# A change to a kernel

A Trainium2 kernel in raw Bass. Each change is traced through the code before it is run; then its result is given, and at the end why.

## The inputs

From the reference program:

~~~python
D_MODEL = 1024
BATCH = 1
SEQ = 512
DEPTH = 1
CHUNK = 64
HEAD_DIM = 64
N_HEADS_FOX = 8
N_HEADS_CHUNK = 8
WIDTH_FOX = N_HEADS_FOX * HEAD_DIM
WIDTH_CHUNK = N_HEADS_CHUNK * HEAD_DIM
LEFT_CHUNKS = 8
BAND_CHUNKS = LEFT_CHUNKS + 1
REL_CLIP = 128
Q_BLOCK = 128
D_FF = 2816
CONV_WIDTH = 3
LN_EPS = 1e-5
N_MOD = 6
PROJ_SIZES = (WIDTH_FOX, WIDTH_FOX, WIDTH_FOX, N_HEADS_FOX,
              WIDTH_CHUNK, WIDTH_CHUNK, WIDTH_CHUNK, D_MODEL, D_MODEL)
PROJ_COLS = sum(PROJ_SIZES)
DEPTH_2 = 2
N_MIXERS = 2
N_META = 16
N_HEADS = 16
QK_NOPE_DIM = 64
QK_ROPE_DIM = 32
QK_HEAD_DIM = QK_NOPE_DIM + QK_ROPE_DIM
V_HEAD_DIM = 64
Q_LORA_RANK = 384
KV_LORA_RANK = 256
ROPE_THETA = 10000.0
POOL_WINDOWS = (2, 4, 8, 16)
N_POOL_GROUPS = len(POOL_WINDOWS)
POOL_GROUP_DIM = D_MODEL // N_POOL_GROUPS
NORM_EPS = 1e-6
N_MLA_LAYERS = len(range(0, DEPTH_2, N_MIXERS))
N_POOL_LAYERS = DEPTH_2 - N_MLA_LAYERS
_drawn_inputs = setup_inputs
def setup_inputs(seed=0):
    out = dict(first_inputs(seed))
    for name, value in second_inputs(seed + 1).items():
        if name != "x":
            out[name + "_2"] = value
    return out
def setup_inputs(seed=0):
    import zlib
    import numpy as np
    out = dict(_drawn_inputs(seed))
    spreads = {}
    factors = {'rel_bias': 2.98, 'conv_b': 5.038, 'b_ada': 2.886, 'ffn_conv_b_2': 5.217}
    for name, (base, spread) in spreads.items():
        noise = np.random.default_rng([zlib.crc32(name.encode()), seed]).standard_normal(out[name].shape)
        drawn = base * np.exp(spread * noise) if base else spread * noise
        out[name] = __import__('jax').numpy.asarray(drawn.astype(out[name].dtype))
    for name, factor in factors.items():
        out[name] = (out[name] * factor).astype(out[name].dtype)
    return out
~~~

## The kernel

This version passes the check below. Parts that the changes do not touch are left out, as marked.

~~~python
from contextlib import ExitStack
import concourse.bass as bass
from concourse import mybir
P = 128
D = 1024
KD = D // P
S1 = 512
META = 16
S2 = S1 + META
H1 = 8
H2 = 16
FF = 2816
# ... lines 13 to 29 left out
ds = bass.ds
# ... lines 31 to 61 left out
def tiles_in(name, k, before=None):
    return sum(1 for n, _, p in BATCH[name][:before] for j in range(n) if (p + j) % 4 == k)
# ... lines 64 to 69 left out
def free_before(name, batch, i, g=0):
    k = (BATCH[name][batch][2] + i) % 4
    return g * tiles_in(name, k) + (FREE0[name][k] + tiles_in(name, k, batch) + i // 4)
# ... lines 73 to 102 left out
ADA_PE = (5, 6, 7)
ADA_DVE = KD - len(ADA_PE)
LAST_DVE = 5
def program(nc, xT, meta, stream, ada, vecs, consts, rel, rope, yT):
    with ExitStack() as ctx:
        def sb(name, cols, dt=F32):
            return ctx.enter_context(nc.sbuf_tensor(name, [P, cols], dt))
# ... lines 110 to 119 left out
        RS = sb("RS", S2)
# ... lines 121 to 129 left out
        cond = sb("cond", 8)
        small = sb("small", 12)
        (lnw_r,) = region(("lnw_r", 2 * 8 * KD + WIDE1, F32R))
        lnw = sb("lnw", 2 * 8 * KD + WIDE1)
# ... lines 134 to 138 left out
        (ada1_w,) = region(("ada1_w", KD * D, F32))
        H_hi = sb("H_hi", KD * S2, F32R)
        H_lo = sb("H_lo", KD * S2, F32R)
        (_, QK, XC, ada_w, ada_acc) = region(
            ("shift", SHIFT, F32), ("QK", 16 * S1, F32), ("XC", KD * S2, F32), ("ada_w", KD * D, F32),
            ("ada_acc", D, F32))
# ... lines 145 to 166 left out
        z_all, band_w = region(("z_all", 5 * D, F32), ("band_w", 4 * P, F32))
# ... lines 168 to 176 left out
        cst_in, set_up, tab_in = sem("cst_in"), sem("set_up"), sem("tab_in")
        dve, act = sem("dve_step"), sem("act_step")
        ada_in = [sem(f"ada_in{i}") for i in range(KD)]
        def ada_rows_of(c, k):
            return (ada1_w if isinstance(c, int) and c == 1 else ada_w)[:, k * D:(k + 1) * D]
        def wait_ada(eng, c, k):
            if c == 1:
                eng.wait_ge(x_in[k], 32)
# ... lines 185 to 193 stand in the diff
            sem(s) for s in ("n_mean", "n_xc", "n_sq", "n_sq_used", "n_ln", "n_r0", "n_rs"))
        sq4_ok, sum4_ok = sem("sq4_ok"), sem("sum4_ok")
        xa_ok = sem("xa_ok")
        lnw_ok, meta_ok = sem("lnw_ok"), sem("meta_ok")
        t_ok, t_hi, h_ok = sem("t_ok"), sem("t_hi"), sem("h_ok")
        f_z, f_ln, f_ok = sem("f_z"), sem("f_ln"), sem("f_ok")
        q_ok = sem("q_ok")
        kr_ok, rope_hi, rope_lo = sem("kr_ok"), sem("rope_hi"), sem("rope_lo")
# ... lines 202 to 260 left out
        def lnw_of(l, j):
            return lnw[:, 64 * l:64 * l + 64].rearrange("p (k j) -> p j k", j=8)[:, j, :]
# ... lines 263 to 286 left out
        def wait_y1(eng, name, s, k):
            if k < 4:
                wait_out(eng, name, 0, k, 0)
            elif s == 0:
# ... lines 291 to 293 left out
        def band(g):
            return bands[:, g * BAND:(g + 1) * BAND] if g < 3 else lnw[:, 0:BAND]
        def band0(g):
            return lnw[:, BAND + 16 * g:BAND + 16 * g + 16]
        def front(g):
            return band_w[:, P * g:P * (g + 1)]
        def z_tile(i, m=None):
            return z_all[:, i * D:(i + 1) * D] if m is None else z_all[:, i * D + m * P:i * D + (m + 1) * P]
# ... lines 302 to 321 left out
        def v1(name, i):
            c = VEC[name]
            if isinstance(i, int):
                return vec[:, c + i:c + i + 1]
            return vec[:, ds(i + c, 1)]
        def wtile(t, slot, kk, m, cols=4):
            o = slot * BLK + (kk * cols + m) * P
# ... lines 329 to 335 left out
        def wait_tile(eng, name, bi, i, g=0):
# ... lines 337 to 343 left out
        def wait_out(eng, name, bi, i, g=0):
            eng.wait_ge(free[(BATCH[name][bi][2] + i) % 4], free_before(name, bi, i, g) + 2)
        def wait_half(eng, name, s, i):
# ... lines 347 to 349 left out
            elif name == "pool":
                eng.wait_ge(tail_ok[1], 6 + i + 1)
            elif m < 3:
# ... lines 353 to 363 left out
        class Chain:
            def __init__(self, eng, s):
                self.eng, self.s, self.base, self.k, self.g, self.per = eng, s, 0, 0, None, 0
            def done(self, ins):
                ins.then_inc(self.s, 1)
                self.k += 1
            def wait(self, back=0):
                n = self.base + self.k - back
                self.eng.wait_ge(self.s, n if self.g is None else self.g * self.per + n)
# ... lines 373 to 385 left out
        def head_raw(name, p, par):
            if name == "q":
                return Q2[:, ds(p * (2 * S2) + par * S2, S2)]
            return K2[64 * par:64 * par + 64, ds(p * S2, S2)]
# ... lines 390 to 402 left out
        def pt2(par, j, a, b):
            if j < 4:
                return PT2[:, (par * 4 + j) * S2 + a:(par * 4 + j) * S2 + b]
            return lnw[0:META, par * 72 + a - 456:par * 72 + b - 456]
        def o_psum2(par, late, sums=None):
            a, b = ((0, 256), (256, S2))[late]
            r = slice(0, P) if sums is None else slice(64 * (par ^ sums), 64 * (par ^ sums) + 64)
# ... lines 410 to 424 left out
        def q_raw1(p, i):
            o = (p // FOX1) * 8 + p % FOX1
            return QK[:, o * S1 + i * QB:o * S1 + (i + 1) * QB]
        def k_raw1(p):
            o = (p // FOX1) * 8 + 4 + p % FOX1
            return QK[:, o * S1:(o + 1) * S1]
        def k_part1(t, p):
            return t[:, (p % 2) * S1:(p % 2 + 1) * S1]
        def rel_part1(t, p, par=None):
            o = (p % 2) * 512 + (par or 0) * 256
            return t[:, o:o + (512 if par is None else 256)]
# ... lines 436 to 449 left out
        def o_psum1(par=None):
            if par is not None:
# ... lines 452 to 457 left out
        def o_turned1(i=None):
            return PS[:, 3, S1:2 * S1] if i is None else PS[:, 3, S1 + i * QB:S1 + (i + 1) * QB]
# ... lines 460 to 464 left out
        def _(sp):
            for k in range(KD):
                sp.dma_start(X[:, k * S2 + META:(k + 1) * S2], xT[k]).then_inc(x_in[k], 16)
            def load_w(n, slot, at=None):
                if at is None:
                    at = n if n > BLK0["forget"] else (n + 1) % (BLK0["forget"] + 1)
                sp.wait_ge(w_lo_ok, n + 1)
                sp.dma_start(w_raw[:, slot * BLK:(slot + 1) * BLK],
                             stream[ds(at, 1)].rearrange("a p c -> p (a c)")).then_inc(w_in[slot], 16)
            def load_ada(n, slot):
                if isinstance(n, int) and n < KD:
                    pass
                elif isinstance(n, int) and n < 2 * KD:
                    sp.wait_ge(x_in[slot], 16)
                    sp.dma_start(ada1_w[:, slot * D:(slot + 1) * D],
                                 ada[ds(n, 1)].rearrange("a p c -> p (a c)")).then_inc(x_in[slot], 16)
                    return
                elif isinstance(n, int) and n < 3 * KD:
# ... lines 483 to 485 left out
                    else:
                        sp.wait_ge(ada_used, c * ADA_DVE + k + 1)
                else:
                    sp.wait_ge(ada_used, n + (2 * ADA_DVE - 3 * KD + 1))
                sp.dma_start(ada_w[:, slot * D:(slot + 1) * D],
                             ada[ds(n, 1)].rearrange("a p c -> p (a c)")).then_inc(ada_in[slot], 16)
# ... lines 492 to 535 left out
        def _(pe):
# ... lines 537 to 539 left out
            def spans(T, name=None):
                return [(0, S1, 0)] if T == S1 else [(*half(s, name), COL2) for s in range(2)]
            def mm3(out, w_h, w_l, x_h, x_l, cuts, start, stop):
                last = None
                for i, (w, x) in enumerate(((w_l, x_h), (w_h, x_l), (w_h, x_h))):
                    for a, b, c0 in cuts:
                        last = pe.matmul(out[:, c0 + a:c0 + b], w, x[:, a:b], start=start and i == 0,
                                         stop=stop and i == 2)
# ... lines 548 to 554 stand in the diff
                    kk = kks[bi_] if isinstance(kks, tuple) else kks
                    pe.wait_ge(w_lo_ok, n + (b + 1 + RING))
                    for m in range(tiles):
                        if bi_ == 0:
                            begin(name, bi, m, g)
                            if place is not None:
                                place(m)
                        for k in range(kk):
                            kt = done + k
                            if m == 0 and h_ready is not None:
                                pe.wait_ge(h_ready[0], h_ready[1] + kt + 1)
                            xh, xl = x(kt)
                            last = mm3(PS[:, (BATCH[name][bi][2] + m) % 4, :], wtile(w_hi, slot, k, m, cols),
                                       wtile(w_lo, slot, k, m, cols), xh, xl, spans(T, name), bi_ == 0 and k == 0,
                                       bi_ == len(blocks) - 1 and k == kk - 1)
                        if bi_ == len(blocks) - 1 and m < tiles - 1:
# ... lines 571 to 577 stand in the diff
                    for k in range(n):
                        pe.wait_ge(ready[k], 16)
                        x = src(k)
                        for a, b, c0 in spans(T):
                            last = pe.matmul(PS[:, 1, c0 + a:c0 + b], ones[:, :], x[:, a:b],
                                             start=k == 0, stop=k == n - 1)
                    last.then_inc(n_mean, 1)
                if cnt_["norm"] and square_of is None:
                    pe.wait_ge(n_rs, cnt_["norm"])
                cnt_["norm"] += 1
                for k in range(n):
                    cnt_["sq"] += 1
                    pe.wait_ge(n_sq, cnt_["sq"])
                    for a, b, c0 in spans(T):
                        square = square_of(k) if square_of is not None else ht(work, k % (4 if mean else 2), T)
# ... lines 593 to 674 left out
            def attention2():
# ... lines 676 to 731 left out
                for p in range(pairs):
                    for t in range(U):
# ... lines 734 to 736 left out
                        elif p + 1 < pairs:
# ... lines 738 to 740 left out
                        elif p + par:
# ... lines 742 to 752 left out
                return last
            def ada_turn(c):
                first = isinstance(c, int) and c < 2
                if first:
                    pe.wait_ge(cond_ok, 1)
                    for i, k in enumerate(ADA_PE):
                        wait_ada(pe, c, k)
# ... lines 760 to 767 stand in the diff
            pe.wait_ge(vec_in, 16)
            pe.wait_ge(shift_ok, 2)
            pe.matmul(PS[:, 2, 512:512 + KD], ones[:, :], vec[:, VEC["ln1_b"]:VEC["ln1_b"] + KD], start=True, stop=True)\
              .then_inc(lnw_ok, 1)
# ... lines 772 to 778 stand in the diff
            pe.matmul(PS[:, 2, 512:512 + 2 * 64], ones[:, :], lnw[:, 0:2 * 64], start=True, stop=True).then_inc(lnw_ok, 1)
            with pe.Fori(0, 2) as g:
                for b in range(4):
                    slot = (BLK0["v"] + b) % RING
                    pe.wait_ge(w_lo_ok, g * 4 + (BLK0["v"] + b + 1 + RING))
                    for t in range(4):
                        if b == 0:
                            begin("v", 0, t, g)
# ... lines 787 to 804 left out
            with pe.Fori(0, 2) as g:
                n = g * 12 + BLK0["merge"]
                batch("merge", 0, g, n, range(0, 4), 4, 2, 4, hx(S1), S1)
                pe.wait_ge(o1_lo, FOX1)
                batch("merge", 1, g, n, range(4, 6), 4, 2, 4, ox("fox"), S1)
                batch("merge", 2, g, n, range(6, 10), 4, 2, 4, hx(S1), S1)
                pe.wait_ge(o1_lo, PAIRS1)
                batch("merge", 3, g, n, range(10, 12), 4, 2, 4, ox("chunk"), S1)
            def mgx(k):
                return mg_hi[:, k * S1:(k + 1) * S1], mg_lo[:, k * S1:(k + 1) * S1]
            batch("out", 0, 0, BLK0["out"], range(4), 4, 2, 4, mgx, S1, (ml_ok, 4))
# ... lines 816 to 819 left out
            def half_block(name, b, s, rows, k0, x, start, stop, begin_tile=None, told=0, teller=None, h_wait=None,
# ... lines 821 to 825 left out
                for m in range(4):
                    if begin_tile is not None:
                        begin_tile(m)
                    for k in range(rows):
                        if m == 0 and h_wait is not None:
                            h_wait(k0 + k)
                        xh, xl = x(k0 + k)
                        last = mm3(PS[:, m, :], wtile(w_h, slot, k, m), wtile(w_l, slot, k, m), xh, xl,
                                   [(*half(s, name), COL2)] if cuts is None else cuts, start and k == 0,
# ... lines 835 to 837 left out
                    if aside is not None:
                        aside(m)
                return last
            def last_pair(name, s, k0, x, h_wait, cuts=None):
# ... lines 842 to 848 left out
                for m in range(4):
                    for i in range(2):
                        for k in range(2):
# ... lines 852 to 855 left out
                            last = mm3(PS[:, m, :], wtile(h_w[i], at[i], k, m), wtile(l_w[i], at[i], k, m), xh, xl,
                                       [(*half(s, name), COL2)] if cuts is None else cuts, False, i == 1 and k == 1)
# ... lines 858 to 861 left out
            def sums_y(name, s, k0, k1):
                l = NORMS1[name]
                for k in range(k0, k1):
# ... lines 865 to 867 left out
                    for j in range(2):
                        o, w = 512 * s + WIDE1 * j, 64 * l + 8 * k
                        last = pe.matmul(PS[:, 0, o:o + WIDE1], tok1(X, k, s, j), lnw[:, w:w + WIDE1],
# ... lines 871 to 873 left out
            def sums_squares(name, s, k0, k1):
                l = NORMS1[name]
                for k in range(k0, k1):
                    pe.wait_ge(sq1_ok, tile1(l, s, k))
                    for j in range(2):
                        o, w = 512 * s + 2 * WIDE1 + WIDE1 * j, 64 * l + 8 * k + 4
                        last = pe.matmul(PS[:, 0, o:o + WIDE1], tok1(sqx, k, s, j), lnw[:, w:w + WIDE1],
# ... lines 881 to 883 left out
            def spread(name, s, i):
                l = NORMS1[name]
                pe.wait_ge(dg1_ok, 2 * value1(l, s, i))
                pe.matmul(spread1(i, s), ones[:, :], diag1(i, s), start=True, stop=True).then_inc(row1_ok, 1)
            def spread_means(name, s):
                spread(name, s, 0)
                if name == "out":
                    spread(name, s, 1)
            def spread_last(name, s):
                if name == "out":
                    spread(name, s, 3)
                spread(name, s, 4)
            def tail1(name, x, rows, ready):
# ... lines 897 to 914 left out
                def beside(b, m):
                    if b == 0 and m < 2:
                        sums_y(name, 0, 4 * m, 4 * m + 4)
                    elif b == 0 and m == 3:
                        spread_means(name, 0)
                    elif b == 1 and m == 3:
                        sums_squares(name, 0, 0, 4)
                    elif b == 2 and m == 0:
                        sums_squares(name, 0, 4, KD)
                    elif b == 2 and m == 3:
                        spread(name, 0, 2)
                for s in range(2):
                    done = r0
                    for i in range(4):
                        b = nb - 4 + i
                        last = half_block(name, nb + b, s, rows[b], done, x, b == 0, i == 3,
                                          begin_tile=(lambda m: begin(name, 0, m, 1)) if b == 0 else None,
                                          told=(4 - s) * (i == 3), teller=tl1_ok, h_wait=ready, cuts=[CUTS1[s]],
                                          aside=(lambda m: beside(i, m)) if s else None)
                        if s:
                            last.then_inc(w_used, 1)
# ... lines 936 to 951 stand in the diff
                        if s:
                            begin(name, 0, m, 0)
                    def h_wait(k):
                        pe.wait_ge(hh1_ok, tile1(l, s, k))
                    for b in range(2 if s else 4):
                        last = half_block(name, b, s, 2, 2 * b, x, b == 0, b == 3,
                                          begin_tile=begin_tile if b == 0 else None,
                                          h_wait=h_wait, cuts=None if cuts is None else [cuts[s]],
                                          aside=None if s else (lambda m: beside(b, m)))
                        if s:
# ... lines 962 to 969 stand in the diff
                j, n = TAIL_N[name], TAILS[name][1]
                bank_free(name, 0, s)
                if n == 4:
                    pe.wait_ge(sum4_ok, (1, 2, None, 3)[j])
                    pe.matmul(psum_half(0, s, name), ones[:, :], hf(RS, 0, s, name), start=True, stop=False)
                for m in range(n):
                    pe.wait_ge(sqm_ok[s], TAIL0[name] + m + 1)
                    last = pe.matmul(psum_half(0, s, name), ones[:, :], hf(work if n == 4 else sqx, m, s, name),
# ... lines 978 to 1005 left out
            def sum_x_squares(name, s, tiles=range(KD)):
                for k in tiles:
# ... lines 1008 to 1045 left out
            def head(name, before, s, h_base):
                def h_wait(k):
                    pe.wait_ge(hh_ok[s], h_base + k + 1)
                for b in range(2 if s else 4):
                    def begin_tile(m):
                        if s == 0:
                            bank_free(before, m, 0)
# ... lines 1053 to 1056 left out
                    if s == 0 and b == 2:
                        sum_x_squares(before, 1)
# ... lines 1059 to 1062 left out
            def pool_rows(i, k):
# ... lines 1064 to 1070 left out
                elif i < 4 and k == KD - 1:
# ... lines 1072 to 1080 left out
            def pool_tiles(s):
                for k in range(KD):
# ... lines 1083 to 1085 left out
                    for i in ((3, 4) if s else (1, 2)):
                        if s and k == 0:
                            z_out(pe, i - 2)
                        elif s == 0 and k == 0:
                            bank_free("down_b", z_psum(i), 0)
                        elif s == 0 and k == 4:
# ... lines 1092 to 1109 left out
            def pool_half(s):
# ... lines 1111 to 1113 left out
                for m in range(8):
                    if s == 0 and m >= 2:
                        pe.wait_ge(mo_a, TAIL0["pool"] + m - 2 + 1)
                    elif s and m == 2:
                        pe.wait_ge(mo_a, TAIL0["pool"] + 8)
                    elif s and m >= 3:
# ... lines 1120 to 1151 left out
            with pe.Fori(1, 11) as g:
                batch("up_a", 0, g, g * 4 + BLK0["up_a"], range(4), 4, 2, 4, hx1, S1)
# ... lines 1154 to 1156 left out
            batch("down_a", 0, 0, BLK0["down_a"], range(12), 4, DOWN_ROWS, 4, mid(S1), S1, (midl_ok, 1))
# ... lines 1158 to 1163 left out
            batch("dqkv", 1, 0, BLK0["dqkv"], range(4, 6), 2, 4, 2, hx(S2), S2, between=q_squares)
# ... lines 1165 to 1216 left out
            def ffn2(up, down, mid0):
                with pe.Fori(1, 11) as g:
                    batch(up, 0, g, g * 4 + BLK0[up], range(4), 4, 2, 4, hx(S2), S2)
                batch(down, 0, 0, BLK0[down], range(12), 4, DOWN_ROWS, 4, mid(S2), S2, (midl_ok, mid0 + 1))
# ... lines 1221 to 1224 left out
            batch("wo", 0, 0, BLK0["wo"], range(4), 4, 2, 4, ox2, S2, (o_lo, 0), None, wo_place)
# ... lines 1226 to 1239 left out
        def _(gp):
# ... lines 1241 to 1247 left out
            def lower_pieces(name, a=0, b=RING, told=True):
                for n in range(BLK0[name] + a, BLK0[name] + b):
                    gp.wait_ge(w_hi_ok, n + 1)
                    for j in range(4):
                        o = slice(n % RING * BLK + j * 256, n % RING * BLK + (j + 1) * 256)
                        ins = gp.tensor_tensor(w_lo[:, o], w_raw[:, o], w_hi[:, o].bitcast(F32), ALU.subtract)
                    if told:
                        ins.then_inc(w_lo_ok, 1)
                if not told:
                    ins.then_inc(pieces_ok, 1)
# ... lines 1258 to 1311 left out
            def lower_doubled(n):
# ... lines 1313 to 1315 left out
                for i, ((lo, _), (_, raw), (hi, _)) in enumerate(parts):
                    ins = gp.tensor_tensor(lo, raw, hi.bitcast(F32), ALU.subtract)
                    if i == 3:
                        ins.then_inc(w_lo_ok, 1)
# ... lines 1320 to 1335 left out
            def lower_o2(p):
                gp.wait_ge(o_hi, p + 2)
                gp.tensor_tensor(OQ_lo[:, ds(p * (2 * S2), S2)], O2[:, :],
                                 OK_hi[:, ds(p * S2 + SHIFT, S2)].bitcast(F32), ALU.subtract).then_inc(o_lo, 1)
# ... lines 1340 to 1411 left out
        def _(act_):
# ... lines 1413 to 1419 left out
            def upper(name, b, g=0):
# ... lines 1421 to 1425 left out
                if isinstance(g, int) and BLK0["uq"] <= n + g * per < BLK0["uk"]:
                    for i, ((out, _), (_, raw)) in enumerate(zip(doubled(w_hi, n, slot), doubled(w_raw, n, slot))):
                        ins = copy(out, raw)
                        if i == 3:
                            ins.then_inc(w_hi_ok, 1)
# ... lines 1431 to 1433 left out
            def stage(name, g=0, take=None, done=0):
                b = RING + done
                for bi, (_, end, _) in enumerate(BATCH[name]):
# ... lines 1437 to 1439 left out
                    if take is not None:
# ... lines 1441 to 1444 left out
            def loop(name, turns, take=None, per=0):
                with act_.Fori(0, turns) as g:
                    chain.turn(g, per)
                    stage(name, g, None if take is None else lambda bi: take(g, bi))
                chain.end(turns)
# ... lines 1450 to 1464 left out
            def deviation(n, T, eps, bank=0, t=None):
                ln, r0 = t if t is not None else (ht(work, 2, T), ht(work, 3, T))
# ... lines 1467 to 1485 left out
            def upper_ahead(before, name, i):
# ... lines 1487 to 1489 left out
                act_.wait_ge(w_used, BLK0[before] + 1 + RING)
# ... lines 1491 to 1495 left out
            def next_upper(name, i):
                upper(name, NB[name] + i, 1)
# ... lines 1498 to 1505 left out
            def root(s, c, name=None):
                act_.wait_ge(sum_ok[s], c)
                act_.activation(hf(work, 2, s, name), psum_half((c + 1) % 2, s, name), ACT.Ln, bias=v1("eps", 1),
                                scale=1.0 / D).then_inc(ln2_ok[s], 1)
# ... lines 1510 to 1512 left out
            def square_x(name, s, tiles=range(KD)):
                for k in tiles:
# ... lines 1515 to 1519 left out
            def grow_pool(b):
# ... lines 1521 to 1523 left out
                for kk in range(4):
                    w = w_raw[:, slot * BLK + kk * 256:slot * BLK + (kk + 1) * 256]
                    ins = copy(w, w, v1("mix_pre", KD + 4 * b + kk))
                ins.then_inc(w_hi_ok, 1)
            def root_pool(s):
                act_.wait_ge(sum_ok[s], 4)
                act_.activation(zcol(s, 1), zstat(s), ACT.Ln, bias=v1("eps", 1), scale=1.0 / D).then_inc(ln2_ok[s], 1)
# ... lines 1531 to 1545 left out
            def split(n, T, hi, scale=None, shift=None):
                for k in range(n):
                    cnt_["t"] += 1
                    act_.wait_ge(t_ok, cnt_["t"])
                    if scale is not None:
# ... lines 1551 to 1596 left out
            def attention2():
# ... lines 1598 to 1612 left out
                def round_o(p):
                    act_.wait_ge(fin_ok, p * 2 + 4)
                    copy(OK_hi[:, ds(p * S2 + SHIFT, S2)], O2[:, :]).then_inc(o_hi, 1)
# ... lines 1616 to 1645 left out
            def ffn(up, down, T, layer, mid0, behind_first=None, behind_up=None):
                a = FIRST.get(down, 0)
                def take(g, u, behind_taps=None):
# ... lines 1649 to 1655 left out
                    if behind_taps is not None:
# ... lines 1657 to 1661 left out
                    for j in range(2):
                        act_.wait_ge(mid_ok, g * 2 + (mid0 + j + 1))
                        copy(mid_hi[:, ds((g * 2 + j) * S2 + a, T - a)], ht(work, 2 * j + 1, T)[:, a:])\
# ... lines 1665 to 1688 left out
            def root1(l, s, second):
                n = 7 * l + (5 if second else 2)
                act_.wait_ge(stat1_ok[s], n)
                if second:
                    act_.activation(col1(s, 12), col1(s, 10), ACT.Ln).then_inc(stat1_ok[s], 1)
                else:
                    act_.activation(col1(s, 4), stat1(s, 4), ACT.Ln, bias=v1("eps", 0), scale=1.0 / D)\
                        .then_inc(stat1_ok[s], 1)
                act_.wait_ge(stat1_ok[s], n + 1)
                ln, r0 = (12, 13) if second else (4, 5)
                act_.activation(col1(s, r0), col1(s, ln), ACT.Exp, scale=-0.5).then_inc(stat1_ok[s], 1)
            def take_row1(l, s, i):
                act_.wait_ge(row1_ok, value1(l, s, i))
                to = {2: h1(RS, 0, s), 3: gate[:, s * HALF1:(s + 1) * HALF1], 4: h1(work, 3, s)}[i]
                copy(to, spread1(i, s)).then_inc(rc1_ok, 1)
# ... lines 1704 to 1716 left out
                copy(h1(H_hi, k, s), w).then_inc(hi1_ok, 1)
            def norm1(name):
                l = NORMS1[name]
                for s in range(2):
                    if s == 0:
                        squares1(l, 0)
                        if l:
# ... lines 1724 to 1731 stand in the diff
                        affine1(s, 0)
                    take_row1(l, s, 4)
# ... lines 1734 to 1746 stand in the diff
                        if s == 0 and 3 <= k < 7:
                            squares1(l, 1, (2 * k - 6, 2 * k - 5))
            act_.dma_start(vec[:, :], vecs).then_inc(vec_in, 16)
            act_.dma_start(ident[:, :], consts[:, 0:P]).then_inc(cst_in, 16)
            act_.dma_start(work[:, 0:2 * P], consts[:, P:]).then_inc(cst_in, 16)
            act_.wait_ge(vec_in, 16)
            act_.activation(cond[:, :], vec[:, VEC["c"]:VEC["c"] + KD], ACT.Silu).then_inc(cond_ok, 1)
            log_and_exp()
            upper("qk", 0)
            norm(KD, S1, 0, lambda k: ht(XC, k), None, True)
# ... lines 1757 to 1760 left out
            for k in range(KD):
                act_.wait_ge(t_ok, k + 1)
                act_.activation(ht(H_hi, k), ht(XC, k), ACT.Identity, bias=mod[:, k:k + 1]).then_inc(t_hi, 1)
# ... lines 1764 to 1772 left out
            with act_.Fori(0, 4) as g:
                for b in range(RING, 2 * RING - 1):
                    upper("qk", b, g)
                for m in range(4):
                    wait_tile(act_, "qk", 0, m, g)
                    act_.activation(QK[:, ds((g * 4 + m) * S1, S1)], psum1(m), ACT.Copy,
# ... lines 1779 to 1782 left out
            act_.wait_ge(ada_used, 2 * ADA_DVE + 4 * KD)
# ... lines 1784 to 1787 left out
            def take_v(g, _):
                for m in range(4):
                    wait_tile(act_, "v", 0, m, g)
                    copy(V_all[:, ds(g * (H1 * V_HEAD) + m * (2 * H1 * V_HEAD), H1 * V_HEAD)]
                         .rearrange("p (h c) -> p h c", c=V_HEAD)[:, :, 0:64],
                         psum1(m).rearrange("p (h c) -> p h c", c=64)).then_inc(free[m], 1)
            loop("v", 2, take_v)
            attention1()
            def take_merge(g, bi):
                for m in range(4):
# ... lines 1798 to 1805 left out
                    if bi == 3:
                        act_.wait_ge(a_ok, g * 4 + (4 + m + 1))
                        copy(mg_hi[:, ds((g * 4 + m) * S1, S1)], acc[:, m * S1:(m + 1) * S1]).then_inc(mh_ok, 1)
            loop("merge", 2, take_merge)
# ... lines 1810 to 1918 left out
            next_upper("down_b", 2)
            next_upper("down_b", 3)
# ... lines 1921 to 1949 left out
        def _(v):
# ... lines 1951 to 1958 left out
            def loop(turns, per, body):
                with v.Fori(0, turns) as g:
                    chain.turn(g, per)
                    body(g)
                chain.end(turns)
# ... lines 1964 to 1969 left out
            def norm(n, T, eps, src=None, xc=None, bank=0, t=None):
                if xc is not None:
                    less_mean(n, T, src, xc)
                cnt_["r0"] += 1
                a, b, r0 = t if t is not None else (ht(work, 0, T), ht(work, 1, T), ht(work, 3, T))
# ... lines 1975 to 1997 left out
            v.wait_ge(cst_in, 32)
            for t, src in ((ident_bf, ident[:, :]), (causal_bf, work[:, 0:P]), (chunk_bf, work[:, P:2 * P]),
                           (ident_r, ident[:, :])):
                v.tensor_copy(t[:, :], src).then_inc(set_up, 1)
            def ada_part(c, g=None, ks=None):
                for k in ks if ks is not None else range(ADA_DVE if g is None else KD):
                    if g is None:
                        wait_ada(v, c, k)
                    else:
                        v.wait_ge(ada_in[k], g * 16 + 16 * c)
                    w, a = ada_rows_of(c, k), ada_sum(c if g is None else g + 2)
                    if k == 0:
                        ins = v.tensor_scalar(a, w, cond[:, 0:1], None, ALU.mult)
                    else:
                        if g is None:
                            v.wait_ge(ada_used, c * ADA_DVE + k)
                        else:
                            v.wait_ge(ada_used, g * KD + (2 * ADA_DVE + k))
                        ins = v.scalar_tensor_tensor(a, w, cond[:, k:k + 1], a, ALU.mult, ALU.add)
                    ins.then_inc(ada_used, 1)
            def ada_out(c, part, told=None):
                v.wait_ge(ada_mm, c + 1)
                if isinstance(part, int):
                    m, mp = (t[:, part * 8:part * 8 + 8] for t in (mod, modp))
                else:
                    m, mp = (t[:, ds(part * 8, 8)] for t in (mod, modp))
                for i in range(2):
                    if i:
                        chain.done(ins)
                    s = PS[:, ada_slot(c) + i, 512:1024].rearrange("p (m c) -> p m c", c=P)[:, :, 0]
                    if isinstance(part, int):
                        o = part * 8 + i * 4
                        ins = v.tensor_tensor(mod[:, o:o + 4], s, vec[:, VEC["b_ada"] + o:VEC["b_ada"] + o + 4], ALU.add)
                    else:
                        ins = v.tensor_tensor(mod[:, ds(part * 8 + i * 4, 4)], s,
                                              vec[:, ds(part * 8 + (VEC["b_ada"] + i * 4), 4)], ALU.add)
                if told is not None:
                    ins.then_inc(told, 1)
                    v.wait_ge(told, c + 1)
                else:
                    chain.done(ins)
                chain.wait()
                chain.done(v.tensor_scalar(mp, m, 1.0, None, ALU.add))
# ... lines 2041 to 2043 left out
            less_mean(KD, S1, x1, lambda k: ht(XC, k))
            ada_part(0)
            norm(KD, S1, LN_EPS)
            ada_part(1, None, range(2))
            ada_out(0, ADA_ORDER[0], shift_ok)
            ada_part(1, None, range(2, ADA_DVE))
# ... lines 2050 to 2053 left out
            def weigh_xc(k):
                x = ht(XC, k)
                v.scalar_tensor_tensor(x, x, modp[:, 8 + k:9 + k], RS[:, 0:S1], ALU.mult, ALU.mult).then_inc(t_ok, 1)
            def lower_h(k):
                cnt_["hi"] += 1
                v.wait_ge(t_hi, cnt_["hi"])
                v.scalar_tensor_tensor(hl(k), ht(XC, k), mod[:, k:k + 1], hh(k).bitcast(F32), ALU.add, ALU.subtract)\
# ... lines 2061 to 2063 left out
            ada_out(1, ADA_ORDER[1], shift_ok)
            weigh_xc(4)
            for k in range(4):
                lower_h(k)
            weigh_xc(5)
            lower_h(4)
            weigh_xc(6)
            lower_h(5)
# ... lines 2072 to 2084 stand in the diff
            flat = lnc[:, 18:18 + KD]
            chain.done(v.tensor_scalar(flat, vec[:, VEC["ln1_b"]:VEC["ln1_b"] + KD], lnc[:, 17:18], None, ALU.add))
            chain.wait()
            chain.done(v.tensor_scalar(lnc[:, 18 + KD:18 + 2 * KD], flat, ALPHA, None, ALU.mult))
            for l in range(2):
                g = vec[:, VEC[("ln1_g", "ln2_g")[l]]:VEC[("ln1_g", "ln2_g")[l]] + KD]
                b = vec[:, VEC["ln2_b"]:VEC["ln2_b"] + KD] if l else flat
                v.tensor_copy(lnw_of(l, 1), g).then_inc(lnw_ok, 1)
# ... lines 2093 to 2110 left out
            chain.done(v.tensor_scalar(lnc[:, 0:16], lnc[:, 0:16], 1.0 / D, None, ALU.mult))
# ... lines 2112 to 2187 left out
            def attention2():
# ... lines 2189 to 2216 left out
                def step(p, t, first, last):
# ... lines 2218 to 2220 left out
                    elif pos == 0 and par:
                        weights(p, t - 1, first)
                    elif pos == 0 and not first:
# ... lines 2224 to 2226 left out
                    elif not last:
# ... lines 2228 to 2241 left out
            def take_merge(g):
# ... lines 2243 to 2253 left out
                for m in range(4):
                    v.wait_ge(mh_ok, g * 4 + (m + 1))
                    o = (g * 4 + m) * S1
                    v.tensor_tensor(mg_lo[:, ds(o, S1)], acc[:, m * S1:(m + 1) * S1],
                                    mg_hi[:, ds(o, S1)].bitcast(F32), ALU.subtract).then_inc(ml_ok, 1)
            loop(2, 0, take_merge)
# ... lines 2260 to 2277 left out
            def means1(l, s):
                v.wait_ge(stat1_ok[s], 7 * l + 1)
                chain.done(v.tensor_scalar(col1(s, 0), stat1(s, 0), -1.0 / D, None, ALU.mult))
# ... lines 2281 to 2285 left out
                chain.done(v.scalar_tensor_tensor(col1(s, 1), stat1(s, 1), -1.0 / D, col1(s, 7), ALU.mult, ALU.subtract))
# ... lines 2287 to 2289 left out
                chain.done(v.scalar_tensor_tensor(col1(s, 2), stat1(s, 2), 1.0 / D, col1(s, 8), ALU.mult, ALU.add))
# ... lines 2291 to 2313 left out
            def deviation1(l, s):
                var, mixed, w, r = col1(s, 3), col1(s, 8), col1(s, 6), col1(s, 9)
                v.wait_ge(stat1_ok[s], 7 * l + 3)
                chain.done(v.tensor_scalar(var, stat1(s, 4), 1.0 / D, LN_EPS, ALU.mult, ALU.add))
                if l == 0:
                    chain.done(v.scalar_tensor_tensor(w, col1(s, 1), -1.0, col1(s, 1), ALU.mult, ALU.mult))
                    chain.wait()
                    chain.done(v.scalar_tensor_tensor(mixed, stat1(s, 5), 1.0 / D, w, ALU.mult, ALU.add))
                else:
                    chain.done(v.tensor_scalar(mixed, stat1(s, 5), 1.0 / D, None, ALU.mult))
# ... lines 2324 to 2341 left out
            def second1(l, s):
                v.wait_ge(stat1_ok[s], 7 * l + 7)
                newton(s, 13, 10, 14)
                diagonal(s, 4, 14)
# ... lines 2346 to 2351 left out
            def make1(l, s, k):
# ... lines 2353 to 2357 left out
                if l == 0:
                    v.wait_ge(z1_ok, tile1(l, s, k))
                    ins = v.scalar_tensor_tensor(w, x, flat1(k)[0], r, ALU.add, ALU.mult)
                else:
                    v.wait_ge(xp1_ok, KD + KD * s + k + 1)
                    ins = v.scalar_tensor_tensor(w, x, v1("mix_pre", k), r, ALU.mult, ALU.mult)
                ins.then_inc(t1_ok, 1)
            def lower1(l, s, k):
                v.wait_ge(hi1_ok, tile1(l, s, k))
                w, hi, lo = h1(work, k % 2, s), h1(H_hi, k, s).bitcast(F32), h1(H_lo, k, s)
                v.tensor_tensor(lo, w, hi, ALU.subtract).then_inc(hh1_ok, 1)
            def norm1(name, part):
                l = NORMS1[name]
                take_half1(name, part, 0)
                means1(l, 0)
                centre1(l, 0)
                for s in range(2):
                    if l == 0 and s == 0:
                        gain1(0)
# ... lines 2377 to 2384 stand in the diff
                        take_half1(name, part, 1)
                    for k in range(KD + 1):
                        if k < KD:
# ... lines 2388 to 2396 stand in the diff
                        if s == 0 and l == 0 and k in (6, 7):
                            gain1(1, range(4 * k - 24, 4 * k - 20))
            def add_means():
                v.wait_ge(rc1_ok, taken1(0, 1, 3))
                for k in range(KD):
                    v.wait_ge(xp1_ok, k + 1)
                    v.tensor_tensor(x1(k), x1(k), gate[:, 0:S1], ALU.add).then_inc(xa_ok, 1)
                v.wait_ge(xa_ok, 2 * KD)
            def ffn(up, T, layer, y0, mid0, a=0):
                def body(g, psum=lambda m: psumT(m, T)):
                    for j in range(2):
                        for tap in range(2):
                            for m in (2 * j, 2 * j + 1):
                                if tap == 0:
                                    v.wait_ge(y_ok, g * 4 + (y0 + m + 1))
                                elif m == 2 * j:
# ... lines 2413 to 2417 left out
                                ins = v.scalar_tensor_tensor(y[:, b:], u[:, b - s:T - s], w, y[:, b:], ALU.mult, ALU.add)
                                chain.done(ins) if tap == 0 else ins.then_inc(free[m], 1)
# ... lines 2420 to 2424 left out
                    for j in range(2):
                        v.wait_ge(midh_ok, g * 2 + (mid0 + j + 1))
                        o = (g * 2 + j) * S2 + a
                        v.tensor_tensor(mid_lo[:, ds(o, T - a)], ht(work, 2 * j + 1, T)[:, a:],
                                        mid_hi[:, ds(o, T - a)].bitcast(F32), ALU.subtract).then_inc(midl_ok, 1)
# ... lines 2430 to 2437 left out
                else:
                    loop(11, 4, body)
# ... lines 2440 to 2446 left out
            v.tensor_scalar(RS[:, 144:160], RS[:, 128:144], 1.0 / D, RMS_EPS, ALU.mult, ALU.add).then_inc(meta_ok, 1)
# ... lines 2448 to 2473 left out
            def root(s, c, name=None):
                a_, b_, r0 = (hf(work, i, s, name) for i in (0, 1, 3))
                v.wait_ge(ln2_ok[s], c)
                chain.done(v.tensor_scalar(b_, psum_half((c + 1) % 2, s, name), 1.0 / D, RMS_EPS, ALU.mult, ALU.add))
# ... lines 2478 to 2530 left out
            def make_bands():
# ... lines 2532 to 2542 left out
                for g in range(4):
# ... lines 2544 to 2553 left out
                    ins = v.tensor_tensor(band0(g), cut_of(g), ones_of(0)[:, 16:32], ALU.subtract)
                    if g < 3:
                        chain.done(ins)
                    else:
                        ins.then_inc(band_ok, 1)
            def root_pool(s):
                v.wait_ge(ln2_ok[s], 4)
                chain.done(v.tensor_scalar(zcol(s, 0), zstat(s), 1.0 / D, RMS_EPS, ALU.mult, ALU.add))
# ... lines 2562 to 2569 left out
            def widen():
                chain.done(v.memset(band_w[:, :], 0.0))
                chain.wait()
                for g in range(4):
# ... lines 2574 to 2576 left out
                    ins = v.tensor_copy(front(g)[0:META, 16:32], band(g)[0:META, 16:32])
                    if g < 3:
                        chain.done(ins)
                    else:
                        ins.then_inc(band_ok, 1)
# ... lines 2582 to 2701 left out
def weight_stream(np, w):
# ... lines 2703 to 2723 left out
    def ffn(up, down):
        a, b = (up[:, i * FF:(i + 1) * FF].reshape(D, KF, P) for i in range(2))
        both = np.stack([a, b], 2).reshape(D, 2 * FF)
# ... lines 2727 to 2736 left out
    z = np.zeros((D, ROPE), np.float32)
# ... lines 2738 to 2756 left out
def vector_table(np, w):
    t = np.zeros((P, NVEC), np.float32)
    def put(name, cols):
        t[:, VEC[name]:VEC[name] + cols.shape[1]] = cols
# ... lines 2761 to 2783 left out
def kernel(**inputs):
# ... lines 2785 to 2798 left out
    arrays = {
# ... lines 2800 to 2802 left out
        "ada": np.concatenate([rows(w["w_ada"][0][:, part * D:(part + 1) * D]) for part in ADA_ORDER]),
# ... lines 2804 to 2814 left out
    return np.ascontiguousarray(got.reshape(D, S1).T)[None]
~~~

## The check

Each version is built for the chip and then run in the instruction-level simulator with its race detector on. The run must end, and the outputs must be finite and agree with the reference within bounds. A version can fail by a data race, a semaphore race, a deadlock, NaN or inf, wrong values, a read of memory that it has not written, or a refusal by the build. The simulator fills memory that was never written with NaN and refuses most reads of bytes that still belong to an earlier tile.

## Change 1, to the kernel above

~~~diff
--- before.py
+++ after.py
@@ -185,9 +185,11 @@
             else:
                 eng.wait_ge(ada_in[k], 16 * (c + 1 if isinstance(c, int) and c == 0 else c))
         def ada_slot(c):
-            return 2 if isinstance(c, int) and c == 1 else 0
+            return 2 if isinstance(c, int) and c in (1, 5) else 0
         def ada_sum(c):
-            return QK[:, 0:D] if isinstance(c, int) and c == 1 else ada_acc[:, :]
+            if isinstance(c, int) and c < 2:
+                return QK[:, 0:D] if c else ada_acc[:, :]
+            return XC[:, ds(c * D - 2 * D, D)]
         ada_used, ada_pe, ada_mm, cond_ok = sem("ada_used"), sem("ada_pe"), sem("ada_mm"), sem("cond_ok")
         shift_ok = sem("shift_ok")
         n_mean, n_xc, n_sq, n_sq_used, n_ln, n_r0, n_rs = (
@@ -548,7 +550,8 @@
                 return last
             def begin(name, batch, i, g):
                 pe.wait_ge(free[(BATCH[name][batch][2] + i) % 4], free_before(name, batch, i, g) + 1)
-            def batch(name, bi, g, n, blocks, tiles, kks, cols, x, T, h_ready=None, between=None, place=None):
+            def batch(name, bi, g, n, blocks, tiles, kks, cols, x, T, h_ready=None, between=None, place=None,
+                      between_at=0):
                 done = 0
                 for bi_, b in enumerate(blocks):
                     slot = (BLK0[name] + b) % RING
@@ -571,7 +574,7 @@
                             last.then_inc(full, 1)
                     last.then_inc(w_used, 1)
                     done += kk
-                    if between is not None and bi_ == 0:
+                    if between is not None and bi_ == between_at:
                         between()
             def norm(n, T, ready, mean, src, bank=0, square_of=None):
                 if mean:
@@ -760,8 +763,10 @@
                         ada_rows(c, ada_rows_of(c, k), cond[:, k:k + 1].to_broadcast([P, P]), i == 0, False)\
                             .then_inc(ada_pe, 1)
                     pe.wait_ge(ada_used, (c + 1) * ADA_DVE)
+                elif isinstance(c, int):
+                    pe.wait_ge(ada_used, c * KD + (2 * ADA_DVE - KD))
                 else:
-                    pe.wait_ge(ada_used, c * KD + (2 * ADA_DVE - KD))
+                    pe.wait_ge(ada_used, c * KD + (2 * ADA_DVE - KD + 1))
                 ada_rows(c, ada_sum(c), ones[:, :], not first, True).then_inc(ada_mm, 1)
             ada_turn(0)
             ada_turn(1)
@@ -772,7 +777,7 @@
             batch("qk", 0, 0, BLK0["qk"], range(4), 4, 2, 4, hx(S1), S1, (h_ok, 0))
             with pe.Fori(0, 3) as g:
                 batch("qk", 0, g + 1, g * 4 + (BLK0["qk"] + 4), range(4), 4, 2, 4, hx(S1), S1,
-                      between=lambda: ada_turn(g + 2))
+                      between=lambda: ada_turn(g + 2), between_at=1)
             ada_turn(5)
             batch("forget", 0, 0, BLK0["forget"], [0], 1, 8, 1, hx(S1), S1)
             pe.wait_ge(lnw_ok, 9)
@@ -936,16 +941,21 @@
                         done += rows[b]
                 spread_last(name, 0)
                 sums_y(name, 1, 0, KD)
-                spread_means(name, 1)
             def head1(name, before, x, cuts=None):
                 l = NORMS1[before]
                 def beside(b, m):
-                    if b == 1 and m == 3:
+                    if b == 0 and m == 0:
+                        spread(before, 1, 0)
+                    elif b == 0 and m == 1 and before == "out":
+                        spread(before, 1, 1)
+                    elif b == 1 and m == 3:
                         sums_squares(before, 1, 0, 4)
-                    elif b == 2 and m == 1:
+                    elif b == 2 and m == 0:
                         sums_squares(before, 1, 4, KD)
+                    elif b == 3 and m == 0:
+                        spread(before, 1, 2)
                     elif b == 3 and m == 2:
-                        spread(before, 1, 2)
+                        spread(before, 1, 3 if before == "out" else 4)
                 for s in range(2):
                     def begin_tile(m):
                         pe.wait_ge(rc1_ok, taken1(l, s, 4))
@@ -962,8 +972,8 @@
                             last.then_inc(w_used, 1)
                     if s:
                         last_pair(name, s, 4, x, h_wait, None if cuts is None else [cuts[s]])
-                    if s == 0:
-                        spread_last(before, 1)
+                    if s == 0 and before == "out":
+                        spread(before, 1, 4)
             def bank_free(name, slot, s):
                 wait_half_out(pe, name, s, TAILS[name][1] - 4 + slot)
             def sum_squares(name, s):
@@ -1724,8 +1734,8 @@
                             next_upper(name, 0)
                             next_upper(name, 1)
                     root1(l, s, 0)
+                    root1(l, s, 1)
                     take_row1(l, s, 2)
-                    root1(l, s, 1)
                     if l == 0:
                         take_row1(l, s, 3)
                     else:
@@ -1734,13 +1744,13 @@
                     if l:
                         affine1(s, 1)
                         affine1(s, 2)
-                    if s == 0 and l:
-                        next_upper(name, 2)
                     for k in range(KD):
                         round1(l, s, k)
+                        if s == 0 and l and k == 1:
+                            next_upper(name, 2)
                         if l and k + 3 < KD:
                             affine1(s, k + 3)
-                        if s == 0 and l and k == 1:
+                        if s == 0 and l and k == 3:
                             next_upper(name, 3)
                         if s and l == 0 and k == 5:
                             upper("up_a", RING)
@@ -2072,13 +2082,15 @@
             weigh_xc(7)
             lower_h(6)
             lower_h(7)
-            def take_qk(g):
-                ada_part(2, g)
-                ada_out(g + 2, g + 2)
-            loop(4, 3, take_qk)
-            chain.done(v.memset(lnw[:, :], 1.0))
             v.wait_ge(lnw_ok, 1)
             chain.done(v.tensor_reduce(lnc[:, 16:17], PS[:, 2, 512:512 + KD], AX.X, ALU.add))
+            ada_part(2, 0)
+            def next_and_out(g):
+                ada_part(2, g + 1)
+                ada_out(g + 2, g + 2)
+            loop(3, 3, next_and_out)
+            ada_out(5, 5)
+            chain.done(v.memset(lnw[:, :], 1.0))
             chain.wait()
             chain.done(v.tensor_scalar(lnc[:, 17:18], lnc[:, 16:17], -1.0 / D, None, ALU.mult))
             chain.wait()
@@ -2377,8 +2389,8 @@
                     deviation1(l, s)
                     if l == 0:
                         chain.wait()
+                    second1(l, s)
                     over1(l, s, 0)
-                    second1(l, s)
                     over1(l, s, 1)
                     over1(l, s, 2)
                     if s == 0:
@@ -2388,9 +2400,10 @@
                             make1(l, s, k)
                         if k + 3 < KD:
                             over1(l, s, k + 3)
-                        if k:
+                        if k and not (s == 0 and k == 2):
                             lower1(l, s, k - 1)
                         if s == 0 and k == 1:
+                            lower1(l, s, 1)
                             means1(l, 1)
                         if s == 0 and 2 <= k < 6:
                             centre1(l, 1, (2 * k - 4, 2 * k - 3))
~~~

### Trace

1. Hunks in order.
- `ada_slot`: turn 5 uses slot 2. `ada_sum`: turns 2 to 5 use slices of XC instead of `ada_acc`.
- `batch` gains `between_at`. `ada_turn` splits integer and looped waits on `ada_used`, the looped one raised by 1. The qk loop calls it after block 1.
- `tail1`/`head1`: spreads 0 and 1 of half 1 move from the tail into block 0 of the head; spread 2 moves to b 3, m 0; spread 3 or 4 to b 3, m 2; the second set of square sums to b 2, m 0.
- ACT `norm1`: `root1(l, s, 1)` precedes `take_row1(l, s, 2)`; `next_upper` 2 and 3 come later.
- DVE: the `lnw_ok` reduce moves ahead; `ada_part` runs one part ahead; the memset of `lnw` comes last.
- DVE `norm1`: `second1` precedes `over1(l, s, 0)`; `lower1(l, 0, 1)` moves to k = 1.

2. Size and ownership of the new sums. XC has 8*528 = 4224 columns. Turn 2 takes 0:1024, turn 3 1024:2048, turn 4 2048:3072, turn 5 3072:4096, all inside. The old XC contents are read by ACT (`t_hi`) and by `lower_h`. DVE reaches `ada_part(2, 0)` after `lower_h(7)`, which waits for the last `t_hi`. `k == 0` writes each slice with `tensor_scalar` before the accumulating reads, so nothing unwritten is read.

3. DVE counts, with ADA_DVE = 5 and KD = 8. Parts 0 and 1 leave `ada_used` at 10. Part 2 takes it to 18, part 3 to 26, part 4 to 34, part 5 to 42. With g' = g + 1 the inner wait is `g'*8 + 10 + k`: for g' = 1, k = 1, it is 19, met by the first operation of part 3. The load wait is `g'*16 + 32`, 48 for part 3, matching `16*c`. Both agree.

4. Can PE turn 3 overwrite banks that DVE still reads for turn 2? Both write slots 0 and 1, columns 512:1024. PE turn 2 waits for 16 + 2 + 1 = 19: part 2 whole and one operation of part 3. Turn 3 waits for 27, the first operation of part 4, which DVE issues after `ada_out(2)`; the last step of `ada_out` follows `chain.wait()` on the PSUM readers. Turn 4 waits for 35, after `ada_out(3)`. The extra 1 is therefore the missing bank release, and the bank hazard is ordered.

5. Turn 5 is an integer, waits for 40 + 2 = 42, and writes slots 2 and 3, columns 512:1024. Those held turn 1's sums, read in `ada_out(1)`, and the `ln1_b` product in slot 2. The reduce of that product now comes before part 2, so 42 implies that it has been read. DVE `ada_out(5, 5)` chooses slot 2 by the same integer test and waits for `ada_mm` 6. The later product into slot 2 waits for `lnw_ok` 9, whose DVE copies follow `ada_out(5, 5)`. Closed.

6. Is there a cycle between turn 2 and part 3? Part 3 runs before `ada_out(2, 2)`, so the 19th operation does not need PE turn 2. Its row needs SP's load, which waits for `ada_used >= 11`, met by part 2's first row. The loop that interleaves the loads is left out; the printed waits give no cycle.

7. Chain counts. `loop(3, 3)` has three completions per turn: one in `ada_out` between halves, one after, one for `modp`. The outside call adds three. The reduce adds one before the loop, absorbed by the base. The `chain.wait()` after the memset also covers the reduce, so `lnc[:, 16:17]` is complete for its reader.

8. Spread 0 of half 1 now sits after tile 0 of head block 0. PE must first see `hh1_ok` for tiles 0 and 1. DVE calls `centre1(l, 1, (0, 1))` at k = 2, and it needs that spread. Would DVE hold tile 1's lowering back? At k = 1 it runs `lower1(0)`, then `lower1(l, s, 1)`, then `means1(l, 1)`. ACT's `round1(1)` needs `make1(1)` only, issued at the start of k = 1, and `affine1(3)` needs `over1(3)`, issued at k = 0. So both tiles are out before DVE blocks. At k = 2 the duplicate is skipped; at k = 3 `lower1(2)` resumes. Eight lowerings remain, in order. No cycle.

9. Squares of half 1: PE at b 2, m 0 needs tiles 4 and 5 lowered and ACT's squares of tiles 6 and 7, issued at k = 6 after `round1(6)`. DVE's `make1(6)` does not need PE's block 2; `centre1` ends at k = 5 with spreads from block 0. At b 3, m 0 PE has seen tile 7 lowered and waits for diagonal 2 of half 1; DVE is then in half 1 with its sums already issued. For `out`, spreads 2, 3, 4 keep their order; for the other, 2 then 4. No cycle.

10. `second1` before `over1(0)`: DVE needs `stat1_ok` 7l + 7, produced by ACT's second root, which now precedes the row copy. Had ACT kept the old order, it would still progress through PE's spread. Both sides advance together. ACT's second root reads col 10 after `stat1_ok` 7l + 5.

11. Does the moved diagonal 4 collide with row 2's diagonal or PSUM row? Formerly `over1(0)` could stand between them. The definitions of `diag1`, `spread1`, `diagonal` and `over1` are left out. Spread 3 already followed spread 2 with only `dg1_ok` as a printed wait. No printed line shows shared storage of rows 2 and 4. The Trainium skill's PSUM page makes simultaneous PE writing and ACT reading of one bank and quadrant an error, so this is a real exposure, unresolved.

12. Head accumulation for half 0 and the spreads for half 1: stats stand at `512 * s`, and square sums of half 1 already ran beside these tiles. `begin_tile` for half 1 still waits for `taken1(l, 1, 4)`, which covers all spreads. `next_upper` 2 and 3 follow `round1(1)` and `round1(3)`, neither of which needs blocks 2 or 3, so the weights still arrive.

13. The riskiest shown access is turn 3's write over turn 2's sums, closed by `2 * ADA_DVE - KD + 1`. The possible sharing in step 11 remains a lesser risk of a race. Everything printed is ordered and counted, so a pass is forecast.

Verdict before the run: it passes the check (chance of passing: 66 in 100).

### Result

The version was refused by the build.

~~~text
AssertionError: a register-held lhsT / LDWEIGHTS address is not supported with float32 operands
  line 578, in batch: between()
  line 780, in <lambda>: between=lambda: ada_turn(g + 2), between_at=1)
  line 770, in ada_turn: ada_rows(c, ada_sum(c), ones[:, :], not first, True).then_inc(ada_mm, 1)
  line 754, in ada_rows: last = pe.matmul(PS[:, ada_slot(c) + m // 4, o:o + P], w[:, m * P:(m + 1) * P], row,
~~~

## Trying a fix

The message refuses a register-held address for the stationary operand of a float32 matmul. In `ada_turn`, `ada_rows(c, ada_sum(c), ones[:, :], not first, True)` gives its second argument as `w`, which `ada_rows` slices as the stationary side. The PE loop `with pe.Fori(0, 3) as g:` calls `ada_turn(g + 2)`, so `c` is a register, and the changed `ada_sum` returns `XC[:, ds(c * D - 2 * D, D)]`; before, turns 2 to 4 read the fixed `ada_acc[:, :]`. A repair must give PE constant addresses while keeping the separate sums that let DVE run one part ahead. Unrolling the three PE turns does that. Turns 2 to 4 then become integers, so their waits must still be 19, 27 and 35, and turn 5 must wait for 42. DVE may keep its register slices, since they are no matmul weights.

~~~diff
--- before.py
+++ after.py
@@ -190,4 +190,6 @@
             if isinstance(c, int) and c < 2:
                 return QK[:, 0:D] if c else ada_acc[:, :]
+            if isinstance(c, int):
+                return XC[:, (c - 2) * D:(c - 1) * D]
             return XC[:, ds(c * D - 2 * D, D)]
         ada_used, ada_pe, ada_mm, cond_ok = sem("ada_used"), sem("ada_pe"), sem("ada_mm"), sem("cond_ok")
@@ -764,8 +766,6 @@
                             .then_inc(ada_pe, 1)
                     pe.wait_ge(ada_used, (c + 1) * ADA_DVE)
-                elif isinstance(c, int):
-                    pe.wait_ge(ada_used, c * KD + (2 * ADA_DVE - KD))
                 else:
-                    pe.wait_ge(ada_used, c * KD + (2 * ADA_DVE - KD + 1))
+                    pe.wait_ge(ada_used, c * KD + (2 * ADA_DVE - KD + (1 if c < 5 else 0)))
                 ada_rows(c, ada_sum(c), ones[:, :], not first, True).then_inc(ada_mm, 1)
             ada_turn(0)
@@ -776,5 +776,5 @@
               .then_inc(lnw_ok, 1)
             batch("qk", 0, 0, BLK0["qk"], range(4), 4, 2, 4, hx(S1), S1, (h_ok, 0))
-            with pe.Fori(0, 3) as g:
+            for g in range(3):
                 batch("qk", 0, g + 1, g * 4 + (BLK0["qk"] + 4), range(4), 4, 2, 4, hx(S1), S1,
                       between=lambda: ada_turn(g + 2), between_at=1)
~~~

Every weight slice of `ada_turn` now starts at a Python constant, so the refusal should go. The unrolled batches keep their counts, and turns 2 to 4 keep the extra 1 that orders bank reuse. The build hid all run-time faults: the left-out load order may clash with running one part ahead, a later writer may share XC's bytes, and the moved spreads may share storage with rows still being read. These weigh more than the unrolling. Chance of passing: 66 in 100.

The patched version passed the check.

The run confirms that the register-held address was what the build refused, and the check found no other fault once it was gone; the patched version was not run on a chip. The patch cures the fault for the check and gives up only the compact PE loop. The plain-slice branch in `ada_sum` was not tested alone. "must still be 19" is too strong for turn 2: 18 completes part 2, and `ada_out(0)` came earlier.

## Why change 1 failed

The deciding rule comes from the message: this builder takes no float32 stationary operand whose address a register holds. XC is declared `F32` in its region entry. Before the change, the PE operand was a Python-fixed slice in every turn, so looping over `g` moved nothing but semaphore thresholds.

On a chip. The build refuses this version, so no program exists and nothing reaches a chip.

The trace in hindsight. Step 2 went wrong by omission. It closed the new slices with "all inside" and "nothing unwritten is read", checking size, ownership and first write, but not whether a slice that moves with a loop register may be a float32 stationary operand. No other step tested this. Steps 3 and 4 counted correctly but answered ordering only, and step 13 ranked an ordering hazard as the riskiest access. Its forecast of a pass was false: ordered and counted accesses do not show that the build accepts each operand's address form.

Step 11's suspicion about diagonal 4 stayed open. The patched version keeps that `norm1` order and passed the check, so no fault there was reported.

To carry over. When a change replaces a fixed matmul operand with a slice indexed by a loop register, check which operand it is and its dtype: this builder refuses a register-held lhsT address with float32 operands, however well the bytes and waits agree.
